# A change to a kernel

A Trainium2 kernel in raw Bass. Each change is traced through the code before it is run; then its result is given, and at the end why.

## The inputs

From the reference program:

~~~python
D_MODEL = 1024
BATCH = 1
SEQ = 1024
DEPTH = 2
DEC_BATCH = 8
DEC_SEQ = 16
PAST_LEN = 1024
CHUNK = 64
N_A = DEPTH // 2
N_B = DEPTH - N_A
HGRN_EXPAND = 128
A_WIDTH = D_MODEL
A_HEADS = A_WIDTH // HGRN_EXPAND
A_DK = HGRN_EXPAND
A_DV = A_WIDTH // A_HEADS
B_HEADS = 16
Q_LORA = 512
KV_LORA = 256
NOPE_DIM = 128
ROPE_DIM = 64
B_DV = 128
B_WIDTH = B_HEADS * B_DV
Q_BLOCK = 128
ROPE_BASE = 10000.0
EPS = 1e-6
NEG_INF = -1e30
ATTN_SCALE = (NOPE_DIM + ROPE_DIM) ** -0.5
ALPHA = (2 * DEPTH) ** 0.25
BETA = (8 * DEPTH) ** -0.25
kernel_name = 'hybrid_hgrn2_mla_yoco_stream_step'
_drawn_inputs = setup_inputs
def setup_inputs(seed: int = 0) -> dict:
    key = jax.random.key(seed)
    ks = jax.random.split(key, 20)
    nrm = lambda k, shp, s: jax.random.normal(k, shp, jnp.float32) * s
    return {
        'x_prompt': nrm(ks[0], (BATCH, SEQ, D_MODEL), 1.0),
        'x_sample': nrm(ks[1], (DEC_BATCH, DEC_SEQ, D_MODEL), 1.0),
        'state_hgrn': nrm(ks[2], (N_A, DEC_BATCH, A_HEADS, A_DK, A_DV), 0.5),
        'cache_ckv': nrm(ks[3], (DEC_BATCH, PAST_LEN, KV_LORA), 1.0),
        'cache_krope': nrm(ks[4], (DEC_BATCH, PAST_LEN, ROPE_DIM), 1.0),
        'w_in_a': nrm(ks[5], (N_A, D_MODEL, 4 * A_WIDTH), D_MODEL ** -0.5),
        'lb_gamma': nrm(ks[6], (N_A + 1, A_WIDTH), 0.1),
        'a_norm_g': 1.0 + nrm(ks[7], (N_A, A_DV), 0.02),
        'w_out_a': nrm(ks[8], (N_A, A_WIDTH, D_MODEL), BETA * A_WIDTH ** -0.5),
        'w_dkv': nrm(ks[9], (D_MODEL, KV_LORA + ROPE_DIM), D_MODEL ** -0.5),
        'kv_norm_g': 1.0 + nrm(ks[10], (KV_LORA,), 0.02),
        'w_uk': nrm(ks[11], (KV_LORA, B_HEADS, NOPE_DIM), KV_LORA ** -0.5),
        'w_uv': nrm(ks[12], (KV_LORA, B_HEADS, B_DV), KV_LORA ** -0.5),
        'w_in_b': nrm(ks[13], (N_B, D_MODEL, Q_LORA + B_WIDTH), D_MODEL ** -0.5),
        'q_norm_g': 1.0 + nrm(ks[14], (N_B, Q_LORA), 0.02),
        'w_uq': nrm(ks[15], (N_B, Q_LORA, B_HEADS * (NOPE_DIM + ROPE_DIM)), Q_LORA ** -0.5),
        'w_out_b': nrm(ks[16], (N_B, B_WIDTH, D_MODEL), BETA * B_WIDTH ** -0.5),
        'ln_g': 1.0 + nrm(ks[17], (DEPTH, D_MODEL), 0.02),
        'ln_b': nrm(ks[18], (DEPTH, D_MODEL), 0.02),
    }
def setup_inputs(seed=0):
    import zlib
    import numpy as np
    out = dict(_drawn_inputs(seed))
    spreads = {}
    factors = {'cache_ckv': 5.324,
     'cache_krope': 8.0,
     'a_norm_g': 8.0,
     'kv_norm_g': 2.73,
     'w_uk': 3.165,
     'q_norm_g': 8.0,
     'w_uq': 2.881}
    for name, (base, spread) in spreads.items():
        noise = np.random.default_rng([zlib.crc32(name.encode()), seed]).standard_normal(out[name].shape)
        drawn = base * np.exp(spread * noise) if base else spread * noise
        out[name] = jnp.asarray(drawn.astype(out[name].dtype))
    for name, factor in factors.items():
        out[name] = (out[name] * factor).astype(out[name].dtype)
    return out
~~~

## The kernel

This version passes the check below. Parts that the changes do not touch are left out, as marked.

~~~python
from contextlib import ExitStack
import numpy as np
import concourse.bass as bass
from concourse import mybir
F32 = mybir.dt.float32
F32R = mybir.dt.float32r
I32 = mybir.dt.int32
ACT = mybir.ActivationFunctionType
ALU = mybir.AluOpType
AX = mybir.AxisListType
P = 128
D = 1024
KD = D // P
SEQ, NSEQ, SLEN, PAST = 1024, 8, 16, 1024
T = SEQ + NSEQ * SLEN
NT = T // P
NPB = SEQ // P
TG = 384
NTG = T // TG
CH = 64
NCH = SEQ // CH
AH = 8
HEADS, QL, KVL, RD, NOPE, DV = 16, 512, 256, 64, 128, 128
# ... lines 24 to 28 left out
BANK = 512
# ... lines 30 to 68 left out
    def sb(self, name, shape, dt=F32):
        return self.ctx.enter_context(self.nc.sbuf_tensor(name, [P] + list(shape), dt))
# ... lines 71 to 75 left out
def round_high(nc, high, x):
    return nc.scalar.activation(high, x, ACT.Identity)
def round_low(nc, low, x, high):
    return nc.vector.tensor_tensor(low, x, high.bitcast(F32), ALU.subtract)
def product(nc, out, left, right, first, last):
    (lh, ll), (rh, rl) = left, right
    nc.tensor.matmul(out, ll, rh, start=first, stop=False)
    nc.tensor.matmul(out, lh, rl, start=False, stop=False)
    return nc.tensor.matmul(out, lh, rh, start=False, stop=last)
GLA_STEPS = ["V0", "V1", "K0", "C0", "S0", "O0", "SI", "K1", "C1", "S1", "OT0", "O1",
             "SO", "SS0", "OT1", "SS1", "SOT"]
def phase_mixer_a(nc, k, x_all):
# ... lines 88 to 90 left out
    with ExitStack() as ctx:
# ... lines 92 to 236 left out
        def _(pe):
# ... lines 238 to 241 left out
            def step(i, h):
# ... lines 243 to 276 left out
                elif s in ("O0", "O1"):
# ... lines 278 to 281 left out
                    for j in range(4):
                        b = 4 * n + j
                        mm = nc.tensor.matmul(out(j), sct[:, j], vn[:, b], start=True, stop=b == 0)
                        if b:
                            mm = nc.tensor.matmul(out(j), blk(qex, b), st[:, b], start=False, stop=True)
                elif s in ("OT0", "OT1", "SOT"):
                    n = ["OT0", "OT1", "SOT"].index(s)
                    pe.wait_ge(on_ready, h * 3 + (n - 2))
                    for j in range(4 if n < 2 else 1):
                        mm = tr(bank, j, on[:, j])
                elif s == "SI":
                    tr(bank, 0, blk(vt, NPB))
                    tr(bank, 1, blk(kdec, NPB))
                    mm = nc.tensor.matmul(out(2), blk(kin, NPB), blk(qin, NPB), start=True, stop=True)
                elif s == "SO":
# ... lines 297 to 300 left out
                    for i in range(NSEQ):
                        mm = nc.tensor.matmul(out(0), qdiag[:, i], sts[:, i], start=False, stop=i == NSEQ - 1)
                else:
                    n = int(s[2])
                    mm = nc.tensor.matmul(out(0, 4), kd8[:], flat(vexp[:, 4 * n:4 * n + 4]), start=True, stop=True)
# ... lines 306 to 317 left out
            def body(h, proj, gla):
# ... lines 319 to 323 left out
                for c in range(4):
# ... lines 325 to 329 left out
                    for tg in range(NTG):
# ... lines 331 to 333 left out
                        for kt in range(KD):
                            cols = slice(tg * TG, (tg + 1) * TG)
                            mm = product(nc, pj[:, c % 2, tg, 0:TG],
# ... lines 337 to 461 left out
        def _(dve):
# ... lines 463 to 485 left out
            def body(h, proj, gla):
# ... lines 487 to 491 left out
                def scores(n):
                    dve.wait_ge(zeroed, 5)
                    dve.wait_ge(pe_did[f"C{n}"], h)
                    nc.vector.copy_predicated(flat(sct[:]), mask_p[:], bank(f"C{n}")).then_inc(out_of[f"C{n}"], 1)
                def states(n):
# ... lines 497 to 501 left out
                    for j in range(4):
# ... lines 503 to 507 left out
                        else:
                            dve.wait_ge(state_step, h * NPB + (c - NPB))
                            last = nc.vector.scalar_tensor_tensor(out=to, in0=st[:, c], scalar=decay_b[:, c:c + 1], in1=cs, op0=ALU.mult, op1=ALU.add)
# ... lines 511 to 522 left out
                def normed(n):
                    w = 4 if n < 2 else 1
                    dve.wait_ge(rs_step, h * 6 + (2 * n - 4))
                    nc.vector.tensor_tensor(on[:, 0:w], osb[:, 0:w], rs[:, 0:w].rearrange("p (a o) -> p a o", o=1).broadcast_to([P, w, P]), ALU.mult).then_inc(on_ready, 1)
                def gated(s, n):
# ... lines 528 to 531 left out
                    cols = slice(4 * P * n, 4 * P * n + w)
                    nc.vector.scalar_tensor_tensor(out=og[:, cols], in0=bank(s)[:, 0:w], scalar=ang[:, 0:1], in1=sg[:, cols], op0=ALU.mult, op1=ALU.mult).then_inc(out_of[s], 1)
                def sample_states(n):
                    dve.wait_ge(pe_did[f"SS{n}"], h)
                    for j in range(4):
                        i = 4 * n + j
                        last = nc.vector.scalar_tensor_tensor(out=sts[:, i], in0=sts[:, i], scalar=decay[:, NCH + i:NCH + i + 1], in1=bank(f"SS{n}")[:, j * P:(j + 1) * P], op0=ALU.mult, op1=ALU.add)
# ... lines 539 to 568 left out
                if proj:
# ... lines 570 to 576 left out
                    for b, o, n, w in ((bp, zp, NCH, CH), (bs, zs, NSEQ, SLEN)):
                        last = nc.vector.tensor_tensor(o, b, b[:, :, w // 2:w // 2 + 1].broadcast_to([P, n, w]), ALU.subtract)
                    for b, o, n, w in ((bp, ep, NCH, CH), (bs, es, NSEQ, SLEN)):
                        last = nc.vector.tensor_tensor(o, b[:, :, w - 1:w].broadcast_to([P, n, w]), b, ALU.subtract)
# ... lines 581 to 621 left out
def phase_output(nc, k, name, nk, w, gated, residual, ln, turn, store):
    with ExitStack() as ctx:
# ... lines 624 to 641 left out
        py = m.ps(n + "_py", [2, 2, BANK])
# ... lines 643 to 694 left out
        def _(pe):
# ... lines 696 to 702 left out
            def body(t, par, ge1, ge2):
# ... lines 704 to 707 left out
                for kt in range(nk):
# ... lines 709 to 711 left out
                    for half in range(2):
                        cols = slice(half * BANK, (half + 1) * BANK)
# ... lines 714 to 763 left out
        def _(dve):
# ... lines 765 to 767 left out
            def turned_low(t, par):
                dve.wait_ge(th_done, t + 1)
                at = k.act_h[:, :, tile_cols(t)]
# ... lines 771 to 814 left out
def phase_latents(nc, k):
# ... lines 816 to 818 left out
    with ExitStack() as ctx:
# ... lines 820 to 918 left out
        def _(act):
# ... lines 920 to 922 left out
            def turned_high(t):
                par, cols = t % 2, slice(t * P, (t + 1) * P)
# ... lines 925 to 930 left out
            for t in tiles:
# ... lines 932 to 936 left out
                nc.scalar.activation(sq[:, 0:KVL], pkv[:, par, 0:KVL], ACT.Square, accum_out=ms[:, 0:1]).then_inc(ms_done, 1)
                act.wait_ge(ms_done, 2 * t + 1)
                nc.scalar.activation(sq[:], pq[:, par], ACT.Square, accum_out=ms[:, 1:2]).then_inc(ms_done, 1)
# ... lines 940 to 943 left out
        def _(dve):
            for i in range(KD):
                dve.wait_ge(wh_ready, i + 1)
                round_low(nc, w_l[:, i], w_raw[:, i % 2], w_h[:, i]).then_inc(wl_ready, 1)
            dve.wait_ge(const_loaded, 64)
            def turned_low(t):
                par, cols = t % 2, slice(t * P, (t + 1) * P)
                if t < NPB:
                    dve.wait_ge(th_k, t + 1)
                    round_low(nc, k.ct_l[:, :, cols], pc[:, par, 0, 0:2 * P].rearrange("p (a q) -> p a q", a=2), k.ct_h[:, :, cols])
                    round_low(nc, k.kr_l[:, cols], pc[:, par, 0, 2 * P:3 * P], k.kr_h[:, cols]).then_inc(tl_k, 1)
                dve.wait_ge(th_q, t + 1)
                round_low(nc, k.cq_l[:, :, cols], pc[:, par, 1].rearrange("p (a q) -> p a q", a=4), k.cq_h[:, :, cols]).then_inc(tl_q, 1)
            for t in tiles:
# ... lines 958 to 966 left out
                nc.vector.tensor_tensor(rt[:, 0], x, both(cos), ALU.mult).then_inc(rope_step, 1)
                nc.vector.tensor_tensor(rt[:, 1], x, both(sin), ALU.mult).then_inc(rope_step, 1)
                dve.wait_ge(rope_step, 2 * t + 2)
                for copy in range(2):
                    nc.vector.tensor_tensor(krn[:, par, copy, 0:half], rt[:, 0, 0], rt[:, 1, 1], ALU.subtract)
                    last = nc.vector.tensor_tensor(krn[:, par, copy, half:], rt[:, 1, 0], rt[:, 0, 1], ALU.add)
                last.then_inc(kr_ready, 1)
                dve.wait_ge(rs_step, 3 * t + 3)
                nc.vector.scalar_tensor_tensor(out=cn[:, par], in0=pkv[:, par, 0:KVL], scalar=rs[:, 0:1], in1=kvg[:], op0=ALU.mult, op1=ALU.mult).then_inc(c_ready, 1)
                nc.vector.scalar_tensor_tensor(out=cqn[:, par], in0=pq[:, par], scalar=rs[:, 1:2], in1=qg[:], op0=ALU.mult, op1=ALU.mult).then_inc(q_ready, 1)
# ... lines 977 to 979 left out
def phase_gates(nc, k):
    d = k.d
    w_in = d["w_in_b"][0].rearrange("(a p) e -> p a e", p=P)
    with ExitStack() as ctx:
# ... lines 984 to 988 left out
        pj = m.ps("g_pj", [2, 3, BANK])
        w_loaded = [m.sem(f"g_w_loaded{i}") for i in range(2)]
        stored = [m.sem(f"g_stored{i}") for i in range(2)]
        wh_ready, wl_ready, proj_done, sigmoid_done, out_done = (m.sem("g_" + s) for s in "wh_ready wl_ready proj_done sigmoid_done out_done".split())
# ... lines 993 to 1002 left out
        def _(sp):
            def body(h, par, later):
                if later:
                    sp.wait_ge(wl_ready, h - 1)
                cols = bass.ds(h * P + QL, P)
                sp.dma_start(w_raw[:, par], w_in[:, :, cols]).then_inc(w_loaded[par], 16)
# ... lines 1009 to 1019 left out
        def _(pe):
            def body(h, par, later):
# ... lines 1022 to 1024 left out
                for tg in range(NTG):
                    cols = slice(tg * TG, (tg + 1) * TG)
                    for kt in range(KD):
                        mm = product(nc, pj[:, par, tg, 0:TG], (w_h[:, par, kt], w_l[:, par, kt]),
                                     (k.act_h[:, kt, cols], k.act_l[:, kt, cols]), kt == 0, kt == KD - 1)
                mm.then_inc(proj_done, 1)
            tiles(pe, body)
        @block.scalar
        def _(act):
            def high(h, par, later):
# ... lines 1035 to 1037 left out
                round_high(nc, w_h[:, par], w_raw[:, par]).then_inc(wh_ready, 1)
# ... lines 1039 to 1057 left out
        def _(dve):
            def low(h, par):
                dve.wait_ge(wh_ready, h + 1)
                round_low(nc, w_l[:, par], w_raw[:, par], w_h[:, par]).then_inc(wl_ready, 1)
            def silu(h, par):
                dve.wait_ge(sigmoid_done, h + 1)
                nc.vector.tensor_tensor(wide(sg[:, par]), pj[:, par, :, 0:TG], wide(sg[:, par]), ALU.mult).then_inc(out_done, 1)
# ... lines 1065 to 1074 left out
QB = SEQ // P
GQ = 2 * P
ORDER = [(0, 0), (1, 3), (0, 1), (1, 2), (1, 1), (0, 2), (1, 0), (0, 3)]
NG = len(ORDER)
STAGE = 4 * 2 * QD + 4 * GQ
UNITS = 2 * NG
def unit(u):
    return u // 4 * 2 + u % 2, u // 2 % 2
def place_of(u):
    G, half = unit(u)
    e, g = ORDER[G]
    return e, 2 * g + half, g
TSTEPS = [(u, i, min(4, 2 * place_of(u)[2] + 2 - i)) for u in range(UNITS)
          for i in range(1 - unit(u)[1], 2 * place_of(u)[2] + 2, 4)]
PROJ = ["QA0", "QA1", "QA2", "QB0", "R0", "R1", "R2", "QB1", "QB2", "UT", "KA0", "KA1", "KB0", "KB1",
        "V0", "V1", "QL", "V2", "V3"]
READS = ["QA0", "QA1", "QA2", "QB0", "R0", "QB1", "R1", "QB2", "UT", "KA0", "R2", "KA1", "KB0", "KB1",
         "V0", "V1", "QL", "V2", "V3"]
PROJ_BANK = [i % 8 for i in range(12)] + [4, 5, 6, 7, 4, 5, 6]
NP = len(PROJ)
# ... lines 1095 to 1100 stand in the diff
WPARTS = len(PIECES)
def phase_heads(nc, k):
    d = k.d
    with ExitStack() as ctx:
        m = Core(nc, ctx)
        OUK, OUV, WW = 4 * 2 * QD, 4 * 2 * QD + 2 * GQ, STAGE
        w_raw = k.stage
        w_h = m.sb("h_w_h", [WW], F32R)
        w_l = m.sb("h_w_l", [WW], F32R)
        qn_h, qn_l = m.sb("h_qn_h", [2, T], F32R), m.sb("h_qn_l", [2, T], F32R)
# ... lines 1111 to 1117 stand in the diff
        cos, sin = m.sb("h_cos", [T]), m.sb("h_sin", [T])
        gate = m.sb("h_gate", [2, GQ])
        ukt = m.sb("h_ukt", [2, KVL])
# ... lines 1121 to 1128 stand in the diff
        S = {n: m.sem("h_" + n) for n in names}
        gate_loaded = [m.sem(f"h_gate_loaded{i}") for i in range(2)]
        og_stored = [m.sem(f"h_og_stored{i}") for i in range(2)]
        block = ctx.enter_context(nc.Block())
        uq = lambda x: x[:, 0:OUK].rearrange("p (a e) -> p a e", a=4)
        uk = lambda x: x[:, OUK:OUV].rearrange("p (a e) -> p a e", a=2)
        uv = lambda x: x[:, OUV:WW].rearrange("p (a e) -> p a e", a=2)
        def view(x, n):
            return x[:, 0, 0:n] if n <= BANK else x[:, :, 0:n // 2]
        def scores_of(u):
            slot = 2 * (u % 2)
# ... lines 1140 to 1147 stand in the diff
            return x[:, sum(PIECES[:i]):sum(PIECES[:i + 1])]
        flat_p = p[:].rearrange("p a b -> p (a b)")
        def rope_part(tg, i, n=1):
            at = (tg % 2) * 4 * TG + i * TG
            return flat_p[:, at:at + n * TG]
        def rope_sums(tg):
            return rope_part(tg, 2, 2)[0:RD].rearrange("p (a b) -> p a b", a=2)
        def pairs(eng, body):
# ... lines 1156 to 1160 left out
        def _(sp):
            def load_w(pr, first):
                if not first:
                    sp.wait_ge(S["wl_ready"], pr * WPARTS)
                    sp.wait_ge(S["proj_done"], pr * NP + (STEP["UT"] + 1 - NP))
                for e in range(2):
                    for at, col, w in ((e * NOPE, 0, NOPE), (2 * NOPE + e * RD, NOPE, RD)):
                        sp.dma_start(uq(w_raw)[:, :, at:at + w], d["w_uq"][0].rearrange("(a p) e -> p a e", p=P)[:, :, bass.ds(pr * (2 * QD) + (e * QD + col), w)]).then_inc(S["uq_loaded"], 16)
                for dst, src in ((uk, "w_uk"), (uv, "w_uv")):
                    sp.dma_start(dst(w_raw), d[src].rearrange("(a p) h n -> p a (h n)", p=P)[:, :, bass.ds(pr * GQ, GQ)]).then_inc(S["ukv_loaded"], 16)
            def rows(x, pr, e):
                return d[x].rearrange("(r e) p t -> r e p t", e=2)[bass.ds(pr, 1), e].rearrange("o p t -> p (o t)")
            def load_gate(pr, g, first):
# ... lines 1174 to 1176 left out
                sp.dma_start(gate[:, g % 2], rows("scratch_gate", pr, e)[:, GQ * qg:GQ * qg + GQ]).then_inc(gate_loaded[g % 2], 16)
            def body(pr, first, last):
                load_gate(pr, 0, first)
                load_gate(pr, 1, first)
                sp.wait_ge(S["proj_out"], pr * NP + NP)
                sp.dma_start(d["scratch_ql"][bass.ds(pr, 1)].rearrange("o p t -> p (o t)"), flat(qlat[:])).then_inc(S["ql_stored"], 16)
                sp.dma_start(d["scratch_qr"][bass.ds(pr, 1)].rearrange("o p t -> p (o t)"), flat(qr[0:RD])).then_inc(S["qr_stored"], 16)
# ... lines 1184 to 1188 left out
                for g in range(NG):
                    sp.wait_ge(S["o_out"], pr * 8 + g + 1)
                    e, qg = ORDER[g]
                    sp.dma_start(rows("scratch_og", pr, e)[:, GQ * qg:GQ * qg + GQ], gate[:, g % 2]).then_inc(og_stored[g % 2], 16)
                    if g + 2 < NG:
# ... lines 1194 to 1198 left out
            sp.wait_ge(S["ql_stored"], 16 * PAIRS)
            sp.wait_ge(S["qr_stored"], 16 * PAIRS)
            for s in og_stored:
                sp.wait_ge(s, 64 * PAIRS)
        @block.gpsimd
        def _(pool):
            def body(pr, first, last):
                for tg in range(NTG):
                    pool.wait_ge(S["rope_step"], pr * 3 + tg + 1)
                    for e in range(2):
# ... lines 1209 to 1214 stand in the diff
            def W(v, a, c):
                return v(w_h)[:, a, c], v(w_l)[:, a, c]
            def proj(pr, s, first):
                i, b = STEP[s], PROJ_BANK[STEP[s]]
                earlier = [j for j in range(i) if PROJ_BANK[j] == b]
                if s == "QA0":
                    pe.wait_ge(S["wl_ready"], pr * WPARTS + 4)
                if s == "UT":
                    pe.wait_ge(S["wl_ready"], pr * WPARTS + WPARTS)
                if earlier:
                    pe.wait_ge(S["proj_out"], pr * NP + earlier[-1] + 1)
# ... lines 1226 to 1232 stand in the diff
                if s == "QL":
                    pe.wait_ge(S["qs_ready"], pr * 2 + 2)
                    for j in range(4):
                        e, a = j // 2, j % 2
                        mm = nc.tensor.matmul(bank[:, b, j * P:j * P + P], ukt[:, e, a * P:a * P + P], qs[:, e], start=True, stop=True)
                elif s[0] in "QR":
                    tg = int(s[-1])
                    cols = slice(tg * TG, tg * TG + TG)
                    for a in range(4):
# ... lines 1242 to 1246 left out
                        mm = product(nc, bank[:, b, 0:TG], left, (k.cq_h[:, a, cols], k.cq_l[:, a, cols]), a == 0, a == 3)
                elif s == "UT":
                    for j in range(4):
                        e, a = j // 2, j % 2
                        mm = nc.tensor.transpose(bank[:, b, j * P:j * P + P], uk(w_raw)[:, a, e * P:e * P + P], k.ident[:])
                elif s[0] == "K":
                    o, cols = P * (s[1] == "B"), slice(BANK * int(s[2]), BANK * int(s[2]) + BANK)
                    for a in range(2):
                        mm = product(nc, bank[:, b], W(uk, a, slice(o, o + P)), (k.ct_h[:, a, cols], k.ct_l[:, a, cols]), a == 0, a == 1)
                else:
                    for j in range(2):
                        cols = slice((2 * int(s[1]) + j) * P, (2 * int(s[1]) + j) * P + P)
                        for a in range(2):
                            mm = product(nc, bank[:, b, j * GQ:j * GQ + GQ], (k.ct_h[:, a, cols], k.ct_l[:, a, cols]), W(uv, a, slice(0, GQ)), a == 0, a == 1)
                mm.then_inc(S["proj_done"], 1)
            def scores(pr, u):
                e, qb, g = place_of(u)
                if u < 2:
                    pe.wait_ge(S["proj_out"], pr * NP + STEP[("KA1", "KB1")[u]] + 1)
                    pe.wait_ge(S["rq_out"], pr * 3 + (1, 3)[u])
                else:
                    pe.wait_ge(S["exp_done"], pr * UNITS + u - 1)
                q = slice(qb * P, qb * P + P)
                n = max(GQ, P * (qb + 1))
                w = n if n <= BANK else n // 2
                for c in range(n // w):
                    out, kc = bank[:, 2 * (u % 2) + c, 0:w], slice(c * w, c * w + w)
                    product(nc, out, (qn_h[:, e, q], qn_l[:, e, q]), (kt_h[:, e, kc], kt_l[:, e, kc]), True, False)
                    nc.tensor.matmul(out, rq[:, e, q], k.kr_l[:, kc], start=False, stop=False)
                    mm = nc.tensor.matmul(out, rq[:, e, q], k.kr_h[:, kc], start=False, stop=True)
                mm.then_inc(S["s_done"], 1)
            def turn(pr, u):
                e, qb, g = place_of(u)
                pe.wait_ge(S["p_ready"], pr * UNITS + u + 1)
# ... lines 1281 to 1293 stand in the diff
                pe.wait_ge(S["t_out"], pr * len(TSTEPS) + last_turn(G // 2 * 4 + 2 + G % 2))
                if G == 0:
                    pe.wait_ge(S["proj_out"], pr * NP + NP)
                if G >= 2:
                    pe.wait_ge(S["o_out"], pr * NG + G - 1)
# ... lines 1299 to 1305 stand in the diff
            for s in PROJ[:NE]:
# ... lines 1307 to 1318 stand in the diff
                        for s in EARLY[u]:
                            proj(pr + 1, s, False)
                    turn(pr, u)
                values(pr, NG - 2)
                if not last:
                    for s in EARLY[UNITS]:
                        proj(pr + 1, s, False)
                values(pr, NG - 1)
            pairs(pe, body)
        @block.scalar
        def _(act):
            def split(pr, i):
                if i == 0:
                    act.wait_ge(S["uq_loaded"], pr * 64 + 64)
                    if not (isinstance(pr, int) and pr == 0):
                        act.wait_ge(S["proj_done"], pr * NP)
                if i == 4:
                    act.wait_ge(S["ukv_loaded"], pr * 32 + 32)
                round_high(nc, piece(w_h, i), piece(w_raw, i)).then_inc(S["wh_ready"], 1)
            def proj(pr, s, first):
                i, b = STEP[s], bank[:, PROJ_BANK[STEP[s]]]
                if s[0] == "R":
                    tg = int(s[1])
                    act.wait_ge(S["rope_sum"], pr * 3 + tg + 1)
                    if tg == 2:
                        if not first:
                            act.wait_ge(S["qr_stored"], pr * 16)
                        nc.scalar.copy(qr[0:RD], rope_sums(tg)[:, :, SEQ - 2 * TG:TG])
                    nc.scalar.activation(rq[0:RD, :, tg * TG:tg * TG + TG], rope_sums(tg), ACT.Identity, scale=SCALE).then_inc(S["rq_high"], 1)
                    return
                act.wait_ge(S["proj_done"], pr * NP + i + 1)
                if s == "UT":
                    nc.scalar.copy(flat(ukt[:]), b).then_inc(S["proj_high"], 1)
                elif s == "QL":
                    if not first:
                        act.wait_ge(S["ql_stored"], pr * 16)
                    nc.scalar.copy(flat(qlat[:]), b).then_inc(S["proj_high"], 1)
                elif s[0] == "Q":
                    e, tg = "AB".index(s[1]), int(s[2])
                    if tg == 2:
                        nc.scalar.copy(qs[:, e], b[:, SEQ - 2 * TG:TG]).then_inc(S["qs_ready"], 1)
                    nc.scalar.activation(qn_h[:, e, tg * TG:tg * TG + TG], b[:, 0:TG], ACT.Identity, scale=SCALE).then_inc(S["proj_high"], 1)
                elif s[0] == "K":
                    e, c = "AB".index(s[1]), int(s[2])
                    round_high(nc, kt_h[:, e, c * BANK:(c + 1) * BANK], b).then_inc(S["proj_high"], 1)
                else:
                    c = int(s[1])
# ... lines 1366 to 1377 stand in the diff
                        continue
                    act.wait_ge(S["t_done"], pr * len(TSTEPS) + i + 1)
                    G, half = unit(u)
# ... lines 1381 to 1387 stand in the diff
                nc.scalar.activation(x[:, 0, 0:P], k.ident[:], ACT.Identity, scale=0.0).then_inc(S["zeroed"], 1)
            for s in PROJ[:NE]:
# ... lines 1390 to 1410 stand in the diff
                    for s in EARLY[UNITS]:
                        proj(pr + 1, s, False)
            pairs(act, body)
        @block.vector
        def _(dve):
            def split(pr, i):
                dve.wait_ge(S["wh_ready"], pr * WPARTS + i + 1)
                round_low(nc, piece(w_l, i), piece(w_raw, i), piece(w_h, i)).then_inc(S["wl_ready"], 1)
            def rope(pr, tg):
                i = STEP[f"R{tg}"]
                dve.wait_ge(S["proj_done"], pr * NP + i + 1)
                x = bank[:, PROJ_BANK[i], 0:TG]
                cols = slice(tg * TG, tg * TG + TG)
                nc.vector.tensor_tensor(rope_part(tg, 0), x, cos[:, cols], ALU.mult)
                for a, b in ((0, 32), (32, 0), (64, 96), (96, 64)):
                    last = nc.vector.tensor_tensor(rope_part(tg, 1)[b:b + 32], x[a:a + 32], sin[a:a + 32, cols], ALU.mult)
                last.then_inc(S["rope_step"], 1)
                dve.wait_ge(S["rope_step"], pr * 3 + tg + 1)
                dve.sem_inc(S["proj_out"], 1)
# ... lines 1430 to 1433 left out
            def scaled_low(out, x, high):
                return nc.vector.scalar_tensor_tensor(out=out, in0=x, scalar=SCALE, in1=high.bitcast(F32), op0=ALU.mult, op1=ALU.subtract)
            def proj(pr, s):
                i, b = STEP[s], bank[:, PROJ_BANK[STEP[s]]]
                dve.wait_ge(S["proj_high"], pr * HIGHS + HIGH_COUNT[s])
                if s in ("UT", "QL"):
                    dve.sem_inc(S["proj_out"], 1)
                elif s[0] == "Q":
                    e, tg = "AB".index(s[1]), int(s[2])
                    at = (slice(None), e, slice(tg * TG, tg * TG + TG))
                    scaled_low(qn_l[at], b[:, 0:TG], qn_h[at]).then_inc(S["proj_out"], 1)
                elif s[0] == "K":
                    e, c = "AB".index(s[1]), int(s[2])
                    at = (slice(None), e, slice(c * BANK, (c + 1) * BANK))
                    round_low(nc, kt_l[at], b, kt_h[at]).then_inc(S["proj_out"], 1)
                else:
                    c = int(s[1])
                    round_low(nc, flat(v_l[:, 2 * c:2 * c + 2]), b, flat(v_h[:, 2 * c:2 * c + 2])).then_inc(S["proj_out"], 1)
            def largest(pr, u):
                dve.wait_ge(S["s_done"], pr * UNITS + u + 1)
                n = P * (place_of(u)[1] + 1)
# ... lines 1455 to 1466 stand in the diff
                        continue
# ... lines 1468 to 1478 stand in the diff
                proj(0, s)
            dve.wait_ge(S["table_loaded"], 32)
            def body(pr, first, last):
                rope(pr, 0)
                rope(pr, 1)
                rope_low(pr, 0)
                dve.wait_ge(S["rq_out"], pr * 3 + 1)
                rope(pr, 2)
                for s in READS[NE + 1:]:
# ... lines 1488 to 1504 stand in the diff
                        for s in EARLY[u]:
                            proj(pr + 1, s)
                    turned(pr, u)
                    if 5 <= u < 5 + WPARTS and not last:
                        split(pr + 1, u - 5)
                gated(pr, NG - 2)
                if not last:
                    for s in EARLY[UNITS]:
                        proj(pr + 1, s)
                gated(pr, NG - 1)
            pairs(dve, body)
KB = PAST // P
KS = PAST + SLEN
KC = 352
KPAD = 3 * KC
QS = HEADS * SLEN
TURNS = ["W1", "W4", "W2", "W3", "K0", "K1", "K2", "K3", "K4", "K5", "K6", "W0"]
BEFORE = TURNS[:4]
NKT = 7
NCP = 3
def phase_samples(nc, k):
    d = k.d
    with ExitStack() as ctx:
# ... lines 1528 to 1538 left out
        pt_h, pt_l = m.sb("s_pt_h", [KB + 1, QS], F32R), m.sb("s_pt_l", [KB + 1, QS], F32R)
        olat = m.sb("s_olat", [2, HEADS, P])
        uv = flat(ql_raw[:].rearrange("p h a t -> p h (a t)")).rearrange("p (a e) -> p a e", a=2)
        gate = m.sb("s_gate", [HEADS, P])
        mx = m.sb("s_mx", [2, 1])
        rsum = m.sb("s_rsum", [2, 1])
        bank = m.ps("s_ps", [8, BANK])
        names = ("q_loaded uv_loaded zeroed qh_ready ql_ready s_done masked max_done exp_done inv_done p_ready t_done t_high t_out "
                 "o_done o_out ch_ready cl_ready uv_done uv_out og_stored").split()
        S = {n: m.sem("s_" + n) for n in names}
# ... lines 1549 to 1555 left out
        def turn_number(i, x):
            if isinstance(i, int):
                n = NKT + sum(len(turns(j)) for j in range(i)) + (turns(i).index(x) if i < NSEQ else BEFORE.index(x))
                return n, 6 + n % 2
            at = NKT + len(turns(0)) - len(TURNS) + TURNS.index(x)
            return i * len(TURNS) + at, 6 + at % 2
# ... lines 1562 to 1572 left out
        def _(sp):
            sp.wait_ge(S["zeroed"], 4)
            def body(i, par, first, last):
# ... lines 1576 to 1579 left out
                if first:
                    sp.wait_ge(k.cache_loaded, 16)
                    sp.sem_inc(c_loaded[0], 16)
# ... lines 1583 to 1596 left out
            sp.dma_start(gate[:], d["scratch_gate"][:, :, SEQ:T].rearrange("h p t -> p h t")).then_inc(S["uv_loaded"], 16)
            for j in range(4):
                sp.wait_ge(S["uv_out"], j + 1)
                sp.dma_start(d["scratch_og"][4 * j:4 * j + 4, :, SEQ:T].rearrange("h p t -> p h t"), gate[:, 4 * j:4 * j + 4]).then_inc(S["og_stored"], 16)
            sp.wait_ge(S["og_stored"], 64)
        @block.gpsimd
        def _(pool):
            for x in (c_raw[0][:, KB], c_raw[1][:, KB], flat(kr_raw[:, 0, KB:KB + 1].rearrange("p o a b -> p o (a b)")), flat(kr_raw[:, 1, KB:KB + 1].rearrange("p o a b -> p o (a b)"))):
                nc.gpsimd.memset(x, 0.0).then_inc(S["zeroed"], 1)
            for x in (ct_h[:, :, :, KS:], ct_l[:, :, :, KS:], kt_h[:, :, KS:], kt_l[:, :, KS:], pt_h[:, KB], pt_l[:, KB]):
                nc.gpsimd.memset(x.bitcast(F32), 0.0).then_inc(S["zeroed"], 1)
        @block.tensor
        def _(pe):
            def turn_bank(n, at):
                if not (isinstance(n, int) and n < 2):
                    pe.wait_ge(S["t_out"], n - 1)
                return bank[:, at]
            def turn_keys(j, n, at, par):
                b = turn_bank(n, at)
                what, a, s0, w = step_of_keys(j)
                if what == "new":
                    for x in range(2):
                        nc.tensor.transpose(b[:, x * P:x * P + P], c_raw[par][:, KB, x * P:x * P + P], k.ident[:])
                    mm = nc.tensor.transpose(b[:, 2 * P:3 * P], kr_raw[:, par, KB].rearrange("p a b -> p (a b)"), k.ident[:])
                else:
                    for x in range(w):
                        src = c_raw[par][:, s0 + x, a * P:a * P + P] if what == "c" else kr_raw[:, par, s0 + x].rearrange("p a b -> p (a b)")
                        mm = nc.tensor.transpose(b[:, x * P:x * P + P], src, k.ident[:])
                mm.then_inc(S["t_done"], 1)
            def turn_weights(j, i, n, at):
                b = turn_bank(n, at)
                pe.wait_ge(S["p_ready"], i * 2 + (1 if j < 2 else 2))
                if j < 4:
                    for x in range(4):
                        s = (4 * (j % 2) + x) * P
                        mm = nc.tensor.transpose(b[:, x * P:x * P + P], p[:, j // 2, s:s + P], k.ident[:])
                else:
                    for x in range(2):
                        mm = nc.tensor.transpose(b[0:SLEN, x * P:x * P + P], p[:, x, PAST:KS], k.ident[:])
                mm.then_inc(S["t_done"], 1)
            def turn(x, i, par):
                if isinstance(i, int) and i < NSEQ and x not in turns(i):
                    return
                n, at = turn_number(i, x)
                if x[0] == "K":
# ... lines 1642 to 1645 left out
                    turn_keys(int(x[1]), n, at, 1 - par)
                else:
                    j = int(x[1])
                    turn_weights(j, i if j == 0 else i - 1, n, at)
            def scores(i, par, qt, beside):
                q = slice(qt * P, qt * P + P)
                for n, c in enumerate((1, 2, 0) if qt == 0 else (0, 1, 2)):
                    if qt == 0 and c == 0 and not (isinstance(i, int) and i < 2):
                        pe.wait_ge(S["o_out"], i - 1)
                    out, kc = bank[:, 3 * qt + c, 0:KC], slice(c * KC, (c + 1) * KC)
                    for a in range(2):
                        product(nc, out, (q_h[:, par, a, q], q_l[:, par, a, q]), (ct_h[:, par, a, kc], ct_l[:, par, a, kc]), a == 0, False)
                    nc.tensor.matmul(out, rq[:, par, q], kt_l[:, par, kc], start=False, stop=False)
                    mm = nc.tensor.matmul(out, rq[:, par, q], kt_h[:, par, kc], start=False, stop=True)
                    if n == 2:
                        mm.then_inc(S["s_done"], 1)
                    if beside[n]:
                        turn(beside[n], i, par)
            def values(i, par, beside):
                if isinstance(i, int):
                    pe.wait_ge(S["t_out"], turn_number(i + 1, "W3")[0] + 1)
# ... lines 1667 to 1670 left out
                for n in range(6):
                    a = n // 3
                    for s in range(n % 3 * 3, n % 3 * 3 + 3):
                        mm = product(nc, bank[:, 0, a * QS:a * QS + QS], (c_h[:, par, s, a * P:a * P + P], c_l[:, par, s, a * P:a * P + P]),
# ... lines 1675 to 1711 left out
            for h in range(HEADS):
                for a in range(2):
                    mm = nc.tensor.matmul(bank[:, h // 4, h % 4 * P:h % 4 * P + P], uv[:, a, h * DV:h * DV + DV], olat[:, a, h], start=a == 0, stop=a == 1)
# ... lines 1715 to 1719 left out
        def _(act):
            def q_high(i, par):
                if not (isinstance(i, int) and i < 2):
                    act.wait_ge(S["s_done"], i * 2 - 2)
                cols = step_columns(i)
# ... lines 1725 to 1738 left out
            def high(x, i, par):
                if isinstance(i, int) and i < NSEQ and x not in turns(i):
                    return
                n, at = turn_number(i, x)
# ... lines 1743 to 1763 left out
            def exp(i, qt):
                act.wait_ge(S["max_done"], i * 2 + qt + 1)
                if qt == 0 and not (isinstance(i, int) and i == 0):
                    act.wait_ge(S["t_done"], turn_number(i, "W4")[0] + 1)
                elif qt == 1 and not (isinstance(i, int) and i == 0):
                    act.wait_ge(S["t_done"], turn_number(i, "W3")[0] + 1)
                nc.scalar.activation(p[:, qt].rearrange("p (a b) -> p a b", a=3), bank[:, 3 * qt:3 * qt + 3, 0:KC], ACT.Exp,
                                     bias=mx[:, qt], accum_out=rsum[:, qt]).then_inc(S["exp_done"], 1)
            def normed(i, qt):
                act.wait_ge(S["inv_done"], i * 2 + qt + 1)
                nc.scalar.activation(p[:, qt], p[:, qt], ACT.Identity, scale=rsum[:, qt]).then_inc(S["p_ready"], 1)
# ... lines 1775 to 1813 left out
        def _(dve):
            def scaled_low(out, x, high):
                return nc.vector.scalar_tensor_tensor(out=out, in0=x, scalar=SCALE, in1=high.bitcast(F32), op0=ALU.mult, op1=ALU.subtract)
            def q_low(i, par):
                dve.wait_ge(S["qh_ready"], i + 1)
                cols = step_columns(i)
# ... lines 1820 to 1824 left out
            def keys_low(j, n, at, par):
# ... lines 1826 to 1831 left out
                else:
                    cols = slice(s0 * P, (s0 + w) * P)
# ... lines 1834 to 1836 left out
            def low(x, i, par):
                if isinstance(i, int) and i < NSEQ and x not in turns(i):
                    return
                n, at = turn_number(i, x)
# ... lines 1841 to 1855 left out
            def largest(i, qt):
                dve.wait_ge(S["s_done"], i * 2 + qt + 1)
                nc.vector.memset(bank[:, 3 * qt + 2, KS - 2 * KC:KC], MASKED).then_inc(S["masked"], 1)
                dve.wait_ge(S["masked"], i * 2 + qt + 1)
                if not (isinstance(i, int) and i == 0):
                    dve.wait_ge(S["exp_done"], i * 2 - 1 + qt)
                nc.vector.tensor_reduce(mx[:, qt], bank[:, 3 * qt:3 * qt + 3, 0:KC], AX.XY, ALU.max, negate=True).then_inc(S["max_done"], 1)
            def inverted(i, qt):
                dve.wait_ge(S["exp_done"], i * 2 + qt + 1)
                nc.vector.reciprocal(rsum[:, qt], rsum[:, qt]).then_inc(S["inv_done"], 1)
# ... lines 1866 to 1916 left out
    with nc.sbuf_tensor("ident", [P, P], F32) as k.ident:
# ... lines 1918 to 1951 left out
~~~

## The check

Each version is built for the chip and then run in the instruction-level simulator with its race detector on. The run must end, and the outputs must be finite and agree with the reference within bounds. A version can fail by a data race, a semaphore race, a deadlock, NaN or inf, wrong values, a read of memory that it has not written, or a refusal by the build. The simulator fills memory that was never written with NaN and refuses most reads of bytes that still belong to an earlier tile. The race detector takes semaphore waits and drains, with what follows from them, as order. Queue order serves between TensorE's matmuls and transposes, except in the row-tile case below; on another engine it does not order a compute instruction's write after an earlier compute instruction's read, whatever the distance. It also counts as data races, when nothing orders them, two engines on one PSUM bank and 32-partition quadrant, reads included; two matmuls from different row tiles of one tiling mode into one bank and quadrant; and two Pool instructions in which different Q7 cores both read or both write the same 16 partitions, the cores being counted from each operand's start partition. A wait on an engine's compute instruction covers its earlier compute instructions. Most reads of SBUF or PSUM bytes last written under another tensor's name are refused, padding included.

## Change 1, to the kernel above

~~~diff
--- before.py
+++ after.py
@@ -1095,6 +1095,8 @@
 HIGH_COUNT = {s: sum(x[0] != "R" for x in PROJ[:i + 1]) for i, s in enumerate(PROJ)}
 HIGHS = HIGH_COUNT[PROJ[-1]]
 STEP = {name: i for i, name in enumerate(PROJ)}
+PB = 4
+TB = 3
 EARLY = {14: ["QA0"], 15: ["QA1"], 16: ["QA2", "QB0"]}
 NE = 4
 PIECES = [2 * QD] * 4 + [2 * GQ] * 2
@@ -1111,7 +1113,7 @@
         rq = m.sb("h_rq", [2, T], F32R)
         kt_h, kt_l = m.sb("h_kt_h", [2, SEQ], F32R), m.sb("h_kt_l", [2, SEQ], F32R)
         v_h, v_l = m.sb("h_v_h", [QB, GQ], F32R), m.sb("h_v_l", [QB, GQ], F32R)
-        p = m.sb("h_p", [3, SEQ])
+        p = m.sb("h_p", [PB, SEQ])
         PLACES = [max(2 * g + 2 for i, (e, g) in enumerate(ORDER) if i % 2 == slot) for slot in range(2)]
         pt_h = [m.sb(f"h_pt_h{i}", [n, GQ], F32R) for i, n in enumerate(PLACES)]
         pt_l = [m.sb(f"h_pt_l{i}", [n, GQ], F32R) for i, n in enumerate(PLACES)]
@@ -1121,8 +1123,8 @@
         qs = m.sb("h_qs", [2, P])
         qlat = m.sb("h_qlat", [4, P])
         qr = m.sb("h_qr", [2, P])
-        mx = m.sb("h_mx", [3, 1])
-        rsum = m.sb("h_rsum", [3, 1])
+        mx = m.sb("h_mx", [PB, 1])
+        rsum = m.sb("h_rsum", [PB, 1])
         bank = m.ps("h_ps", [8, BANK])
         names = ("uq_loaded ukv_loaded zeroed wh_ready wl_ready table_loaded proj_done proj_high proj_out rope_step rope_sum rq_high rq_out s_done masked max_done "
                  "exp_done inv_done p_ready t_done t_high t_out pv_done o_out ql_stored qr_stored qs_ready").split()
@@ -1140,8 +1142,10 @@
             return view(bank[:, slot:slot + 2], P * (place_of(u)[1] + 1))
         def weights_of(u):
             n = P * (place_of(u)[1] + 1)
-            x = p[:, u % 3, 0:n]
+            x = p[:, u % PB, 0:n]
             return x if n <= BANK else x.rearrange("p (a b) -> p a b", a=2)
+        def value_out(G):
+            return bank[:, 7, G % 2 * GQ:G % 2 * GQ + GQ]
         def last_turn(u):
             return max(i for i, (uu, _, _) in enumerate(TSTEPS) if uu == u) + 1
         def piece(x, i):
@@ -1209,6 +1213,9 @@
                         rows = slice(e * RD, (e + 1) * RD)
                         done = nc.gpsimd.tensor_tensor(rope_sums(tg)[:, e], rope_part(tg, 0)[rows], rope_part(tg, 1)[rows], ALU.add)
                     done.then_inc(S["rope_sum"], 1)
+                for u in range(UNITS):
+                    pool.wait_ge(S["inv_done"], pr * UNITS + u + 1)
+                    nc.gpsimd.tensor_scalar(weights_of(u), weights_of(u), rsum[:, u % PB], None, ALU.mult).then_inc(S["p_ready"], 1)
             pairs(pool, body)
         @block.tensor
         def _(pe):
@@ -1226,7 +1233,7 @@
                 elif not first:
                     if b < 4:
                         pe.wait_ge(S["exp_done"], pr * UNITS - 1 + b // 2)
-                    elif b < 6:
+                    elif b < 7:
                         pe.wait_ge(S["t_out"], pr * len(TSTEPS))
                     else:
                         pe.wait_ge(S["o_out"], pr * NG)
@@ -1281,13 +1288,13 @@
                 for i, (uu, place, w) in enumerate(TSTEPS):
                     if uu != u:
                         continue
-                    if i >= 2:
-                        pe.wait_ge(S["t_out"], pr * len(TSTEPS) + i - 1)
+                    if i >= TB:
+                        pe.wait_ge(S["t_out"], pr * len(TSTEPS) + i - TB + 1)
                     else:
-                        pe.wait_ge(S["proj_out"], pr * NP + STEP[("QL", "V2")[i]] + 1)
+                        pe.wait_ge(S["proj_out"], pr * NP + STEP[("QL", "V2", "V3")[i]] + 1)
                     for j in range(w):
                         key = 2 * g + 1 - (place + j)
-                        mm = nc.tensor.transpose(bank[:, 4 + i % 2, j * P:j * P + P], p[:, u % 3, key * P:(key + 1) * P], k.ident[:])
+                        mm = nc.tensor.transpose(bank[:, 4 + i % TB, j * P:j * P + P], p[:, u % PB, key * P:(key + 1) * P], k.ident[:])
                     mm.then_inc(S["t_done"], 1)
             def values(pr, G):
                 e, g = ORDER[G]
@@ -1299,7 +1306,7 @@
                 nb = 2 * (g + 1)
                 for i in range(nb):
                     b, cols = nb - 1 - i, slice(e * P, e * P + P)
-                    mm = product(nc, bank[:, 6 + G % 2, 0:GQ], (v_h[:, b, cols], v_l[:, b, cols]),
+                    mm = product(nc, value_out(G), (v_h[:, b, cols], v_l[:, b, cols]),
                                  (pt_h[G % 2][:, i], pt_l[G % 2][:, i]), i == 0, i == nb - 1)
                 mm.then_inc(S["pv_done"], 1)
             pe.wait_ge(S["zeroed"], 4)
@@ -1307,12 +1314,13 @@
                 proj(0, s, True)
             def body(pr, first, last):
                 for s in PROJ[NE:]:
-                    if s in ("V0", "V1"):
-                        scores(pr, int(s[1]))
+                    if s in ("V1", "QL"):
+                        scores(pr, ("V1", "QL").index(s))
                     proj(pr, s, first)
+                scores(pr, 2)
                 for u in range(UNITS):
-                    if u + 2 < UNITS:
-                        scores(pr, u + 2)
+                    if u + 3 < UNITS:
+                        scores(pr, u + 3)
                     if u >= 4 and u % 4 < 2:
                         values(pr, u // 4 * 2 - 2 + u % 2)
                     if u in EARLY and not last:
@@ -1366,12 +1374,9 @@
                     round_high(nc, flat(v_h[:, 2 * c:2 * c + 2]), b).then_inc(S["proj_high"], 1)
             def exp(pr, u):
                 act.wait_ge(S["max_done"], pr * UNITS + u + 1)
-                if u >= 3:
-                    act.wait_ge(S["t_done"], pr * len(TSTEPS) + last_turn(u - 3))
-                nc.scalar.activation(weights_of(u), scores_of(u), ACT.Exp, bias=mx[:, u % 3], accum_out=rsum[:, u % 3]).then_inc(S["exp_done"], 1)
-            def normed(pr, u):
-                act.wait_ge(S["inv_done"], pr * UNITS + u + 1)
-                nc.scalar.activation(weights_of(u), weights_of(u), ACT.Identity, scale=rsum[:, u % 3]).then_inc(S["p_ready"], 1)
+                if u >= PB:
+                    act.wait_ge(S["t_done"], pr * len(TSTEPS) + last_turn(u - PB))
+                nc.scalar.activation(weights_of(u), scores_of(u), ACT.Exp, bias=mx[:, u % PB], accum_out=rsum[:, u % PB]).then_inc(S["exp_done"], 1)
             def turned(pr, u):
                 for i, (uu, place, w) in enumerate(TSTEPS):
                     if uu != u:
@@ -1381,7 +1386,7 @@
                     if half == 0 and G >= 2 and place == 1:
                         act.wait_ge(S["pv_done"], pr * NG + G - 1)
                     q = slice(half * P, half * P + P)
-                    round_high(nc, pt_h[G % 2][:, place:place + w, q], bank[:, 4 + i % 2, 0:w * P].rearrange("p (a q) -> p a q", a=w)).then_inc(S["t_high"], 1)
+                    round_high(nc, pt_h[G % 2][:, place:place + w, q], bank[:, 4 + i % TB, 0:w * P].rearrange("p (a q) -> p a q", a=w)).then_inc(S["t_high"], 1)
             for i in range(WPARTS):
                 split(0, i)
             for x in (pt_h[0], pt_h[1], pt_l[0], pt_l[1]):
@@ -1390,21 +1395,19 @@
                 proj(0, s, True)
             def body(pr, first, last):
                 for s in READS[NE:]:
-                    if s == "V0":
+                    if s == "V1":
                         exp(pr, 0)
-                    if s == "V1":
-                        normed(pr, 0)
+                    if s == "QL":
                         exp(pr, 1)
                     proj(pr, s, first)
+                exp(pr, 2)
                 for u in range(UNITS):
-                    if u + 1 < UNITS:
-                        normed(pr, u + 1)
                     if u in EARLY and not last:
                         for s in EARLY[u]:
                             proj(pr + 1, s, False)
                     turned(pr, u)
-                    if u + 2 < UNITS:
-                        exp(pr, u + 2)
+                    if u + 3 < UNITS:
+                        exp(pr, u + 3)
                     if 5 <= u < 5 + WPARTS and not last:
                         split(pr + 1, u - 5)
                 if not last:
@@ -1455,12 +1458,12 @@
                 b, end = (0, n) if n <= BANK else (1, n // 2)
                 nc.vector.memset(bank[0:CH, 2 * (u % 2) + b, end - CH:end], MASKED).then_inc(S["masked"], 1)
                 dve.wait_ge(S["masked"], pr * UNITS + u + 1)
-                if u >= 3:
-                    dve.wait_ge(S["exp_done"], pr * UNITS + u - 2)
-                nc.vector.tensor_reduce(mx[:, u % 3], scores_of(u), AX.X if n <= BANK else AX.XY, ALU.max, negate=True).then_inc(S["max_done"], 1)
+                if u >= PB:
+                    dve.wait_ge(S["exp_done"], pr * UNITS + u - PB + 1)
+                nc.vector.tensor_reduce(mx[:, u % PB], scores_of(u), AX.X if n <= BANK else AX.XY, ALU.max, negate=True).then_inc(S["max_done"], 1)
             def inverted(pr, u):
                 dve.wait_ge(S["exp_done"], pr * UNITS + u + 1)
-                nc.vector.reciprocal(rsum[:, u % 3], rsum[:, u % 3]).then_inc(S["inv_done"], 1)
+                nc.vector.reciprocal(rsum[:, u % PB], rsum[:, u % PB]).then_inc(S["inv_done"], 1)
             def turned(pr, u):
                 for i, (uu, place, w) in enumerate(TSTEPS):
                     if uu != u:
@@ -1468,11 +1471,11 @@
                     dve.wait_ge(S["t_high"], pr * len(TSTEPS) + i + 1)
                     G, half = unit(u)
                     at = (slice(None), slice(place, place + w), slice(half * P, half * P + P))
-                    round_low(nc, pt_l[G % 2][at], bank[:, 4 + i % 2, 0:w * P].rearrange("p (a q) -> p a q", a=w), pt_h[G % 2][at]).then_inc(S["t_out"], 1)
+                    round_low(nc, pt_l[G % 2][at], bank[:, 4 + i % TB, 0:w * P].rearrange("p (a q) -> p a q", a=w), pt_h[G % 2][at]).then_inc(S["t_out"], 1)
             def gated(pr, G):
                 dve.wait_ge(S["pv_done"], pr * NG + G + 1)
                 dve.wait_ge(gate_loaded[G % 2], pr * 64 + 16 * (G // 2) + 16)
-                nc.vector.tensor_tensor(gate[:, G % 2], bank[:, 6 + G % 2, 0:GQ], gate[:, G % 2], ALU.mult).then_inc(S["o_out"], 1)
+                nc.vector.tensor_tensor(gate[:, G % 2], value_out(G), gate[:, G % 2], ALU.mult).then_inc(S["o_out"], 1)
             for i in range(WPARTS):
                 split(0, i)
             for s in PROJ[:NE]:
@@ -1488,17 +1491,19 @@
                     if s[0] == "R":
                         rope_low(pr, int(s[1]))
                         continue
-                    if s == "V0":
+                    if s == "V1":
                         largest(pr, 0)
-                    if s == "V1":
+                    if s == "QL":
                         inverted(pr, 0)
                         largest(pr, 1)
                     proj(pr, s)
+                inverted(pr, 1)
+                largest(pr, 2)
                 for u in range(UNITS):
-                    if u + 1 < UNITS:
-                        inverted(pr, u + 1)
                     if u + 2 < UNITS:
-                        largest(pr, u + 2)
+                        inverted(pr, u + 2)
+                    if u + 3 < UNITS:
+                        largest(pr, u + 3)
                     if u >= 4 and u % 4 < 2:
                         gated(pr, u // 4 * 2 - 2 + u % 2)
                     if u in EARLY and not last:
~~~

### Trace

1. The diff, in order.
- Constants `PB = 4`, `TB = 3`.
- `p`, `mx`, `rsum` go from 3 slots to `PB`.
- `weights_of` uses `u % PB`. New `value_out(G)` is bank 7, half `G % 2`.
- Pool gains the multiply of `p` by `rsum`, incrementing `p_ready`.
- `proj` on PE: bank 6 now waits on `t_out` instead of `o_out`.
- `turn`: banks 4, 5, 6 rotate; step 2 waits for V3.
- `values` writes `value_out(G)` in place of bank `6 + G % 2`.
- PE body: scores move to V1 and QL, then `scores(2)`, then three units ahead.
- ACT: `exp` waits at distance `PB`, `normed` is removed, `turned` reads bank `4 + i % TB`, and the body runs three ahead.
- DVE: `largest` and `inverted` are re-indexed, `turned` uses three banks, `gated` reads `value_out(G)`, and the body runs three ahead.

2. Space. `p` grows by 4096 bytes per partition, `mx` and `rsum` by 8 together. The printed phase tensors, in bytes:
- `w_h` + `w_l` 20480, stage 10240, `qn` 18432, `rq` 9216
- `kt` 16384, `v` 16384, `p` 16384
- `pt` 24576 (PLACES 4 and 8)
- `cos`/`sin` 9216, `gate` + `ukt` + `qs` + `qlat` + `qr` 8192, `mx` + `rsum` 32

That gives 149536. The persistent `ct`, `kr`, `cq` and `ident`, if shaped as their slices suggest, add about 61952, for about 211488. Against about 208 KiB this is tight but inside. The persistent declarations are left out, so a refusal cannot be read from the print.

3. Pool multiply. Input and output are SBUF F32, and `rsum[:, u % PB]` is a per-partition scalar; no PSUM operand appears. It waits `inv_done >= pr*16 + u + 1`, so the reciprocal and the exp behind it are complete. `turn(u)` waits `p_ready >= pr*16 + u + 1`. Start partitions are 0 throughout, so each core stays on its own 16. This operand is ordered on both sides.

4. Slot reuse of `p`, `rsum`, `mx`. `exp(4)` overwrites slot 0 and waits `t_done` to `last_turn(0)`; that transpose followed `p_ready` 1, so Pool's reads of `p` and `rsum` slot 0 are over. `largest(4)` waits `exp_done >= 1`, so `mx` slot 0 was consumed. Unit 15 behaves alike with unit 11. For the next pair, rope scratch covers floats 0 to 3071 of `p`. `rope` waits for `proj_done` of R0, which PE issues after `turn(15)`, itself behind `p_ready` 16 of the pair. Units 1 and 2 write over rope scratch only after `rq_out` reaches `pr*3 + 3` through `scores(1)`; `exp(0)` touches only floats 0 to 255, inside slot 0 (unit 0 has qb = 0, n = 128), after `rq_out` 1. Could `exp(0)` meet a later rope(2) use of `rope_part(2, 0)`, which also starts at float 0? ACT runs `exp(0)` after its own R2 in READS, whose `rope_sum` wait puts DVE's products and Pool's reads behind it. That closes the slots.

5. Turn banks. Step i uses bank `4 + i % 3`. Steps 0, 1, 2 wait for QL (bank 4), V2 (bank 5), V3 (bank 6), matching `PROJ_BANK`'s last entries `4, 5, 6`. Step 3 waits `t_out >= pr*len + 1`, which is step 0's reader. For the next pair, R2 in bank 6 waits for all of the pair's `t_out`, and QB1 in bank 7 waits `o_out >= pr*8`. The three banks line up.

6. Progress.
- `scores(2)` waits `exp_done >= 1`; ACT runs `exp(0)` before reading V1, fed by `largest(0)` before DVE's V1 and `scores(0)` before PE's V1.
- In a middle trip u = 5, PE's `scores(8)` waits `exp_done >= 7`, that is `exp(6)`, issued by ACT at u = 3 and fed by `largest(6)` at DVE u = 3.
- Late, QA0 at u = 14 waits `exp_done >= 15`; `exp(14)` is issued at ACT u = 11.

No cycle shows.

7. Bank 7 now carries both halves of the values: G = 0 in columns 0 to 255, G = 1 in columns 256 to 511. Can PE write one half while DVE reads the other? `gated(0)` waits `pv_done >= 1` and reads `value_out(0)` on 128 partitions at DVE u = 4. `values(1)` on PE is at u = 5. Its waits are `t_out` to `last_turn(2*0 + 2 + 1)`, i.e. unit 3, and, since `if G >= 2` is false, nothing on `o_out`. DVE's `turned(3)` is at u = 3, before `gated(0)` in DVE's order, so that wait does not cover `gated(0)`.

8. Does anything else between them on PE cover it? After `values(0)` come `turn(4)`, `scores(8)`, `values(1)`. `turn(4)`: unit 4 has G = 2, g = 1, half 0, so `range(1, 4, 4)` gives a single step; its `t_out` wait is for three steps earlier, before unit 4. Its `p_ready` 5 needs `inverted(4)`, at DVE u = 2. `scores(8)` needs `exp(6)`, whose maximum is at DVE u = 3. All of these precede `gated(0)`. Nothing orders `values(1)` after `gated(0)`.

9. Does the later `o_out` wait help? At G = 2 it demands `pr*8 + 1`, i.e. `gated(0)` only; at G = 3, `gated(1)` only, one short of the neighbouring `gated(2)`. The distance of two suited two banks. The Trainium skill's page on PSUM says a TensorE write and a VectorE read on the same bank and quadrant at once collide even at disjoint columns, so the half-bank split does not separate them. Accumulation bits are not the trouble: PE finishes group 0 before group 1's first matmul clears the bank.

10. Forecast. The slot, turn-bank and Pool changes close. The space total is tight but not shown to overflow. `values(1)` against `gated(0)` on bank 7 is unordered on every schedule, from the first pair of heads, and the detector counts that as a PSUM data race. That is the expected first failure.

Verdict before the run: it fails with a data race (chance of passing: 4 in 100).

### Result

The version failed with a data race.

~~~text
PsumBankConflict: PSUM bank conflict (core 0): DVE READ(h_ps) and the earlier PE WRITE(h_ps) both use PSUM bank 7, partitions 0-31, and nothing orders them: the earlier instruction is PE instruction #5440 and engine DVE is only synchronized with PE instructions through #5420.
Prior Instruction I-6053 :  PE Matmult out=[dt.float32@h_ps_set+3840:[[4096, 128], [1, 256]]] in=[dt.float32r@h_pt_h1_set+768:[[2048, 128], [1, 256]], dt.float32r@h_v_h_set+1152:[[2048, 128], [1, 128]]] start_tensor_calc=False stop_tensor_calc=False tile_size=(128, 128) tile_position=(0, 0) 
Current Instruction I-8412 : DVE TensorTensor wait:S[h_gate_loaded0]>=16 out=[dt.float32@h_gate_set:[[512, 128], [1, 256]]] in=[dt.float32@h_ps_set+3584:[[4096, 128], [1, 256]], dt.float32@h_gate_set:[[512, 128], [1, 256]]] op=AluOpType.mult  update:S[h_o_out]++1
~~~

## Trying a fix

Steps 7 to 9 found this. The PE write at 3840 (7 * 512 + 256) is `value_out(1)`, #5440; the DVE read at 3584 is `gated(0)`, synchronized only through #5420. Every `values(G)` needs `o_out` to cover `gated(G - 1)`, so both the guard and the count must change.

~~~diff
--- before.py
+++ after.py
@@ -1302,6 +1302,6 @@
                 if G == 0:
                     pe.wait_ge(S["proj_out"], pr * NP + NP)
-                if G >= 2:
-                    pe.wait_ge(S["o_out"], pr * NG + G - 1)
+                if G >= 1:
+                    pe.wait_ge(S["o_out"], pr * NG + G)
                 nb = 2 * (g + 1)
                 for i in range(nb):
~~~

Each group's writes now follow the previous group's read of bank 7, and QB1 already waits for the pair's last read. Progress holds: `gated(0)` at DVE u = 4 needs only `values(0)` and `largest(7)`, whose scores PE issues before `values(1)`; `gated(6)` precedes DVE's early projections. No space is added. The remaining risk is a fault in the Pool multiply or the three-bank rotation that the first one hid. Chance of passing: 88 in 100.

The patched version passed the check.

The run confirms that `pe.wait_ge(S["o_out"], pr * NG + G)` from G = 1 orders the bank 7 accesses for the checker; no chip ran it. It cures the fault and gives up the overlap of `values(G)` with `gated(G - 1)`. "Every `values(G)`" is too wide: for G = 0 the `proj_out` wait serves, and for G = 2, 4 and 6 the `t_out` wait already covers `gated(G - 1)`. "Needs only" is false too: `gated(0)` also waits for `gate_loaded[0]` and follows `inverted(6)`. Nor does `gated(6)` precede all of DVE's early projections: QA0 at u = 14 and QA1 at u = 15 come before it, and only QA2 and QB0 come after. PE issues QA0 and QA1 before `values(6)`, so neither waits for `gated(6)` and progress still holds. No other printed place needs mending.

## Why change 1 failed

The rule is the check's own, and the Trainium skill's page on PSUM agrees: two engines on one bank and 32-partition quadrant collide, disjoint columns included. Before the change, `6 + G % 2` put neighbouring groups into different banks, so a wait at a distance of two was enough. By that page, overlapping accesses on a chip raise `PSUM_COLLISION`, and colliding reads mostly return wrong data (not run on a chip).

The trace in hindsight. Steps 7 and 8 decided it, and step 9 is right that the G = 3 wait reaches only `gated(1)`.

One false detail, in step 4: "`exp(0)` touches only floats 0 to 255". With n = 128, `weights_of(0)` is floats 0 to 127; the conclusion there stands.

Step 2 rested on left-out declarations for the persistent tensors. The result settles that doubt, since the build accepted the space. The patched version keeps the four slots, the three turn banks and the multiply on Pool as step 3 traced it, so its pass settles the doubts about slots, Pool and progress for the checker.

To carry over. When two alternating PSUM outputs are merged from two banks into halves of one, recheck each wait that was set for a distance of two: the next TensorE group must wait for the other engine's read of the previous half, since disjoint columns of one bank and quadrant still collide.
